# A change to a kernel

A Trainium2 kernel in Tile. Each change is traced through the code before it is run; then its result is given, and at the end why.

## The inputs

From the reference program:

~~~python
D_MODEL = 1024
BATCH = 1
SEQ = 256
DEPTH = 1
CTX_LEN = 256
GRID_W = 64
EPS = 1e-6
N_MOD = 9
D_FF = 2816
M_HEADS = 4
M_HD = 128
M_W = M_HEADS * M_HD
CONV_W = 3
CHUNK = 128
POOL_WINDOWS = (2, 4, 8, 16)
POOL_GROUPS = len(POOL_WINDOWS)
POOL_W = 512
POOL_GW = POOL_W // POOL_GROUPS
MIX_W = M_W + POOL_W
M_COLS = 3 * M_W + 4 * M_HEADS
IN_COLS = M_COLS + POOL_W
DEPTH_2 = 2
CHUNK_2 = 64
Q_BLOCK = 128
N_BRANCHES = 3
BRANCH_WIDTH = 512
SB_HEADS = 8
SB_HEAD_DIM = BRANCH_WIDTH // SB_HEADS
CONV_CHANNELS = BRANCH_WIDTH
CONV_WIDTH = 31
GLA_HEADS = 4
GLA_KEY_DIM = BRANCH_WIDTH // 2
GLA_VALUE_DIM = BRANCH_WIDTH
GLA_HEAD_K = GLA_KEY_DIM // GLA_HEADS
GLA_HEAD_V = GLA_VALUE_DIM // GLA_HEADS
GLA_GATE_RANK = 16
GLA_GATE_TAU = 16.0
NORM_EPS = 1e-6
IN_WIDTHS = (
    BRANCH_WIDTH, BRANCH_WIDTH, BRANCH_WIDTH,
    2 * CONV_CHANNELS,
    GLA_KEY_DIM, GLA_KEY_DIM, GLA_VALUE_DIM,
    GLA_VALUE_DIM,
    GLA_GATE_RANK,
    N_BRANCHES * D_MODEL,
)
def setup_inputs(seed=0):
    out = dict(first_inputs(seed))
    for name, value in second_inputs(seed + 1).items():
        if name != "x":
            out[name + "_2"] = value
    return out
def setup_inputs(seed=0):
    import zlib
    import numpy as np
    out = dict(_drawn_inputs(seed))
    spreads = {}
    factors = {'conv_b': 3.141,
     'i_bias': 6.059,
     'head_norm': 2.898,
     'conv_ln_b_2': 5.466,
     'gla_b_alpha_2': 8.0}
    for name, (base, spread) in spreads.items():
        noise = np.random.default_rng([zlib.crc32(name.encode()), seed]).standard_normal(out[name].shape)
        drawn = base * np.exp(spread * noise) if base else spread * noise
        out[name] = __import__('jax').numpy.asarray(drawn.astype(out[name].dtype))
    for name, factor in factors.items():
        out[name] = (out[name] * factor).astype(out[name].dtype)
    return out
~~~

## The kernel

This version passes the check below. Parts that the changes do not touch are left out, as marked.

~~~python
# ... lines 1 to 5 stand in the diff
F32 = mybir.dt.float32
F32R = mybir.dt.float32r
AF = mybir.ActivationFunctionType
ALU = mybir.AluOpType
PSUM = bass.MemoryType.PSUM
P = 128
D = 1024
KD = 8
NF = 22
HD = 512
NEG = -1.0e30
PIECE = 1024
NA = 16
C_ID, C_TRI, C_NEG, C_GT, C_MEAN, C_IND, C_END = 0, 128, 256, 384, 512, 640, 642
class Builder:
    def __init__(self, ctx, tc, nc, a):
        self.ctx, self.tc, self.nc, self.a = ctx, tc, nc, a
        self.cst = ctx.enter_context(tc.tile_pool(name="cst", bufs=1))
        self.b2 = None
        self.last_norm = None
        self.pair = []
# ... lines 27 to 36 stand in the diff
        t = (pool or self.cst).tile(shape, F32, name="l_" + name)
        self.nc.sync.dma_start(out=t, in_=self.a[name] if src is None else src)
        return t
    def bank(self, tag="s"):
        return self.pp.tile([P, HD], F32, tag=tag, name="ps" + tag)
    def pieces(self, ctx, n):
        self.wh = ctx.enter_context(self.tc.tile_pool(name="wh", bufs=n, side="right", reuse_waits="tile"))
    def chunk(self, src, n, w):
        raw = self.wp.tile([P, PIECE], F32, tag="raw", name="raw")
        r = raw[:, :n * w].rearrange("p (a b) -> p a b", b=w)
        self.last_dma = self.nc.sync.dma_start(out=r, in_=src)
        return r
# ... lines 49 to 52 left out
    def split(self, src, n, w, pool=None, slots=None):
        out = []
        m = PIECE // w
        for j0 in range(0, n, m):
            nr = min(m, n - j0)
            raw = self.chunk(src[:, j0:j0 + nr], nr, w)
            if slots:
                hi, lo = slots.pop(0)
            else:
                hi, lo = [(pool or self.wh).tile([P, PIECE], F32R, tag=q, name=q) for q in ("hi", "lo")]
            h, l = [q[:, :nr * w].rearrange("p (a b) -> p a b", b=w) for q in (hi, lo)]
            self.hilo(h, l, raw)
            out += [(h[:, i], l[:, i]) for i in range(nr)]
        return out
    def mm3(self, out, st, mv, first, last):
        mm = self.nc.tensor.matmul
        mm(out=out, lhsT=st[0], rhs=mv[0], start=first, stop=False)
        mm(out=out, lhsT=st[0], rhs=mv[1], start=False, stop=False)
# ... lines 71 to 77 stand in the diff
        nc.vector.tensor_scalar(out=m[:, :width], in0=ss, scalar1=c / n, scalar2=c * 1e-6,
                                op0=ALU.mult, op1=ALU.add)
        r = self.sm.tile([P, 4], F32, tag="rs", name="rs")
        nc.gpsimd.tensor_tensor(out=r[:, :width], in0=m[:, :width], in1=self.mhalf[:, :width],
                                op=ALU.pow)
        return r[:, :width]
    def sq(self, src, acc, scale=1.0):
        j = self.sm.tile([P, HD], F32, tag="junk", bufs=1, name="junk")
        self.nc.scalar.activation(out=j[:, :src.shape[-1]], in_=src, func=AF.Square, scale=scale, accum_out=acc)
    def sq_half(self, src, ss, hf, c=1.0):
        self.sq(src, ss[:, hf:hf + 1], 1.0 / (32.0 * c))
        if hf == 0:
            self.nc.vector.tensor_scalar(out=ss[:, 0:1], in0=ss[:, 0:1], scalar1=1e-6 / (c * c), scalar2=None, op0=ALU.add)
    def rstd2(self, ss):
        m = self.sm.tile([P, 4], F32, tag="ms", name="ms")[:, 0:1]
        self.nc.vector.tensor_tensor(out=m, in0=ss[:, 0:1], in1=ss[:, 1:2], op=ALU.add)
# ... lines 94 to 96 left out
    def transposes(self, ps, src, n):
        for i in range(n):
            b = slice(i * P, i * P + P)
            self.nc.tensor.transpose(ps[:, b], src[:, b], self.ident)
# ... lines 101 to 103 left out
    def stats(self, z, hf, ss, grow, c):
        self.sq_half(z, ss, hf, c)
        if self.b2:
            y = self.b2.tile([P, HD], F32, tag="yz", bufs=4, name="yz")
        elif hf == 0:
            if not self.pair:
                t = self.md.tile([P, D], F32, tag="mraw", bufs=2, name="yz")
                self.pair = [t[:, HD:], t[:, :HD]]
            y = self.pair.pop()
        else:
            y = self.sm.tile([P, HD], F32, tag="y", bufs=3, name="yz")
        self.nc.vector.tensor_tensor(out=y, in0=z, in1=grow[:, hf * HD:hf * HD + HD], op=ALU.mult)
        return y
    def residual(self, y, ss, x, norm=True, gpre=None):
# ... lines 118 to 120 left out
        hs = (slice(0, HD), slice(HD, D))
        for hf, s in enumerate(hs):
            nc.vector.scalar_tensor_tensor(out=x[:, s], in0=y[hf], scalar=r, in1=x[:, s],
                                           op0=ALU.mult, op1=ALU.add)
# ... lines 125 to 129 left out
        if self.b2 is None:
            y = [self.mp.tile([P, HD], F32, tag="xs", bufs=2, name="xs") for _ in hs]
        for hf, s in enumerate(hs):
# ... lines 133 to 145 left out
    def pre_g(self, y, h, t):
        for hf in range(2):
# ... lines 148 to 150 left out
            ks = slice(4 * hf, 4 * hf + 4)
            ts = slice(t * P, t * P + P)
            self.hilo(h[0][:, ks, ts], h[1][:, ks, ts], v)
    def pre_mod(self, xs, A, S, i, h, t):
        for hf in range(2):
            ps = self.bank()
            self.transposes(ps, xs[hf], 4)
            v = ps.rearrange("p (k t) -> p k t", t=P)
            ks = slice(4 * hf, 4 * hf + 4)
            ts = slice(t * P, t * P + P)
            tmp = self.sm.tile([P, 4, P], F32, tag="y", bufs=3, name="tmp")
            for q in range(4):
                k = 4 * hf + q
                self.affine(hf, tmp[:, q], v[:, q], A, S, k, i)
            self.hilo(h[0][:, ks, ts], h[1][:, ks, ts], tmp)
    def affine(self, on_dve, out, src, A, S, k, i):
        nc = self.nc
        sc, sh = A[:, k, i:i + 1], S[:, k, i:i + 1]
        if on_dve:
            nc.vector.tensor_scalar(out=out, in0=src, scalar1=sc, scalar2=sh, op0=ALU.mult, op1=ALU.add)
        else:
# ... lines 172 to 177 stand in the diff
            tmp = self.sm.tile([P, HD], F32, tag="y", bufs=3, name="tmp")
            for i in (1, 0):
                c = slice(256 * (1 - i), 256 * (2 - i))
                self.affine(k % 2, tmp[:, c], ps[:, c], A, S, k, i)
            self.hilo(h[0][:, k], h[1][:, k], tmp)
    def ffn_a(self, pool, wa, h, T, side=iter(()), rate=1, late=None, wx=None):
        fs = range(2 if late else 4 if wx else 0, NF)
        def room():
            out = []
            for tag, n in ([("ga", NA), ("gb", NF - NA)] if T > 256 else [("g", NF)]):
                hi, lo = [pool.tile([P, n, T], F32R, tag=tag + q, name=tag + q) for q in ("_hi", "_lo")]
                out += [(hi[:, f], lo[:, f]) for f in range(n)]
            return out, hi, lo
        if wx:
            g, ghi, glo = room()
            w = []
            for gu, p in enumerate((None, wx)):
                with (self.tc.issue_after(self.first_norm.ins) if gu else ExitStack()):
                    w.append([x for c in range(2) for x in
                              self.split(wa[2 * gu + c].rearrange("p (k j) n -> p k (j n)", j=4), 4, HD, p)])
            for t in range(2):
                ts = slice(t * P, t * P + P)
                ps = [self.bank("g") for _ in range(2)]
                for gu in range(2):
                    for k in range(KD):
                        if gu and k == 4:
                            self.flush()
                        self.mm3(ps[gu], [h[0][:, k, ts], h[1][:, k, ts]], w[gu][k], k == 0, k == KD - 1)
                gt = self.silu_mul(ps, HD)
                pt = self.bank()
                self.transposes(pt, gt, 4)
# ... lines 209 to 229 stand in the diff
            for gu in range(2):
                for k in range(KD):
                    self.mm3(ps[gu], w[KD * gu + k], [h[0][:, k], h[1][:, k]], k == 0, k == KD - 1)
                if rate > 1:
                    next(side, None)
            self.gated(ps, g[f], T)
            for _ in range(1 if rate == 1 else rate - 2):
                next(side, None)
        for _ in side:
            pass
        return g
    def silu_mul(self, ps, T):
        nc = self.nc
        sg = self.sm.tile([P, HD], F32, tag="y", bufs=3, name="y")
        nc.scalar.activation(out=sg[:, :T], in_=ps[0], func=AF.Silu)
        g = self.sm.tile([P, HD], F32, tag="y", bufs=3, name="g")
# ... lines 246 to 249 left out
    def down(self, wb, s, nf, NT, tail, grow, c, done, pool=None, slots=None):
# ... lines 251 to 253 left out
        while nt < len(steps) and sum(n for _, _, n in steps[-nt - 1:]) <= tail:
            nt += 1
        z = [[None, None] for _ in range(NT)]
        ss = [self.sm.tile([P, 2], F32, tag=f"ss{t}", name="ss") for t in range(NT)]
        def run(t, hf, f, n, w):
            if f == 0:
                z[t][hf] = self.bank("s" if NT == 4 and hf else "g")
            ts = slice(t * P, t * P + P)
            for q in range(n):
                self.mm3(z[t][hf], [v[:, ts] for v in s[f + q]], w[q], f + q == 0, f + q == nf - 1)
# ... lines 264 to 269 left out
        def get(hf, f, n, slots):
            return hf, f, n, self.split(wb[hf][:, f:f + n], n, HD, pool, slots)
        for st in steps[:len(steps) - nt]:
            w = get(*st, None)
            for t in range(NT):
                run(t, *w)
        if callable(slots):
            slots = slots()
        ws = [get(*st, slots) for st in steps[len(steps) - nt:]]
        for t in range(NT):
            for i, w in enumerate(ws):
# ... lines 281 to 307 stand in the diff
    def mod_sums(self, blk, accs):
        nc = self.nc
        for k in range(KD):
            c = self.md.tile([P, D], F32, tag="mraw", bufs=2, name="mraw")
            nc.sync.dma_start(out=c, in_=self.a["wmod"][blk // 3, :, k])
            for i, acc in enumerate(accs):
                sc = self.sT[:, k, i:i + 1]
                if k == 0:
                    nc.vector.tensor_scalar(out=acc, in0=c, scalar1=sc, scalar2=None, op0=ALU.mult)
# ... lines 317 to 333 stand in the diff
            if j:
                self.one_plus(dst[:, :, :n], g, slice(0, KD))
    def mod_rows(self, g, tiles):
        nc = self.nc
        yield from self.mod_sums(3 * g + 2, tiles)
        for hf in range(2):
            s = slice(hf * HD, hf * HD + HD)
            b = self.sm.tile([P, HD], F32, tag="y", bufs=3, name="brow")
            nc.sync.dma_start(out=b[0:1], in_=self.a["bgate"][g:g + 1, s])
            for t in tiles:
                nc.vector.tensor_tensor(out=t[0:1, s], in0=t[0:1, s], in1=b[0:1], op=ALU.add)
            pss = []
            for t in tiles:
                hi, lo = [self.sm.tile([P, HD], F32R, tag="y", bufs=3, name="row" + q) for q in "hl"]
                self.hilo(hi, lo, t[:, s])
                pss.append(self.bank())
                nc.tensor.matmul(out=pss[-1], lhsT=self.nones, rhs=hi, start=True, stop=False)
                nc.tensor.matmul(out=pss[-1], lhsT=self.nones, rhs=lo, start=False, stop=True)
            npo = self.sm.tile([P, HD], F32, tag="y", bufs=3, name="npo")
            nc.sync.dma_start(out=npo, in_=self.a["npost1"][g:g + 1, s].to_broadcast([P, HD]))
            for t, ps in zip(tiles, pss):
                nc.vector.scalar_tensor_tensor(out=t[:, s], in0=ps, scalar=-1.0, in1=npo, op0=ALU.mult, op1=ALU.mult)
            yield
    def block1(self):
        nc, tc, a = self.nc, self.tc, self.a
# ... lines 359 to 366 stand in the diff
        self.mp = st.enter_context(tc.tile_pool(name="mp", bufs=1))
        st2 = ExitStack()
# ... lines 369 to 374 stand in the diff
        stg = ExitStack()
        gp = stg.enter_context(tc.tile_pool(name="gp", bufs=1))
        self.md = stg.enter_context(tc.tile_pool(name="md", bufs=1))
        for q in ("_hi", "_lo"):
            gp.tile([P, NF - NA, 512], F32R, tag="gb" + q, name="first")
        xs = gp.tile([P, 4, D], F32, tag="ga_hi", name="xs")
        for t in range(4):
            s2 = self.sm.tile([P, 2], F32, tag="s2", name="s2")
# ... lines 383 to 392 stand in the diff
        with stg:
            def mods():
                with tc.issue_after(self.last_dma.ins):
                    self.scb = [self.bcast("gr0%d" % i, a["cc"][i:i + 1], self.mp) for i in range(2)]
                    for t in self.scb:
                        nc.scalar.activation(out=t, in_=t, func=AF.Silu)
                    g1 = self.mod_cols(1, 2)
                    for _ in range(2):
                        next(g1)
                        yield
                yield from g1
                yield from self.mod_cols(2, 1)
                rows.extend(self.mp.tile([P, D], F32, tag="gr0%d" % i, name="grow") for i in range(2))
                yield from self.mod_rows(0, rows[:2])
# ... lines 407 to 413 stand in the diff
                i = 0 if t >= 2 else 1
                xs = self.residual(z, ss, toks[t])
                self.pending.append(lambda: self.pre_mod(xs, A1, S1, i, h, t))
            def room():
                free.extend(self.slots(gp.tile([P, 8192], F32R, tag="ga_hi", name="wxh")) +
                            self.slots(gp.tile([P, 6144], F32R, tag="ga_lo", name="wxl")))
                return free
            free = []
            self.down(a["fb0"], g, NF, 4, 6, [grc0, grc0, grx0, grx0], 0.5, done, None, room)
            w = self.split(a["wi1"][0], KD, HD, None, free)
            vps = []
            for t in range(4):
# ... lines 426 to 428 left out
                for k in range(KD):
                    ts = slice(t * P, t * P + P)
                    self.mm3(vps[t], [h[0][:, k, ts], h[1][:, k, ts]], w[k], k == 0, k == KD - 1)
# ... lines 432 to 434 left out
        with tc.tile_pool(name="m1", bufs=1) as mp1, tc.tile_pool(name="m1r", bufs=2) as mr1:
            mix = self.mixer1(hp, mp1, mr1, h, vps)
        self.open_b2()
        def done(t, z, ss):
            xs = self.residual(z, ss, self.x[t])
            self.pending.append(lambda: self.pre_mod(xs, A2, S2, 0, h, t))
        h = self.new_h(self.b2, 256)
        with tc.tile_pool(name="wx1", bufs=1, reuse_waits="tile") as wx:
# ... lines 443 to 446 left out
        grx2 = self.b2.tile([P, D], F32, tag="grow", name="grow")
        with tc.tile_pool(name="md", bufs=2, reuse_waits="tile") as self.md:
# ... lines 449 to 451 left out
    def ffn(self, i, h, grow, nxt, side=iter(())):
        with ExitStack() as st:
            gp = st.enter_context(self.tc.tile_pool(name="g2", bufs=1, reuse_waits="tile"))
            wx = st.enter_context(self.tc.tile_pool(name="wx", bufs=6, reuse_waits="tile"))
            g = self.ffn_a(gp, self.a["fa%d" % i], h, 256, side, wx=wx)
            h = self.new_h(self.b2, 256) if nxt else None
            self.down(self.a["fb%d" % i], g, NF, 2, 10, [grow, grow], 0.5, self.chain2(nxt, grow, h), wx)
        return h
    def chain2(self, nxt, grow, h):
        gpre = None
        if nxt:
            gpre = self.bcast("gpre", self.a["npre2"][nxt[0], nxt[1]:nxt[1] + 1], self.b2)
        def done(t, z, ss):
            r = self.residual(z, ss, self.x[t], nxt is not None, gpre)
            if nxt:
# ... lines 467 to 470 left out
    def bcast(self, name, src, pool, n=D):
        t = pool.tile([P, n], F32, tag=name, name=name)
        self.nc.sync.dma_start(out=t, in_=src.to_broadcast([P, n]))
        return t
    def dump(self, name, tiles):
        if name in self.a:
            for t, s in enumerate(tiles):
                self.nc.sync.dma_start(out=self.a[name][t * P:(t + 1) * P], in_=s)
    def mixer1(self, hp, mp, mr, h, vps):
        nc, tc, a = self.nc, self.tc, self.a
        mm = nc.tensor.matmul
        LAT = slice(256, 512)
        ALL = slice(0, 512)
        hk = lambda k, s: [h[0][:, k, s], h[1][:, k, s]]
        cw = self.load("conv1_w", [P, 4, 3], mp)
        cb = self.load("conv1_b", [P, 4], mp)
        wq = mp.tile([P, 4, P], F32, tag="wq", name="wq")
        nc.sync.dma_start(out=wq, in_=a["wq1"])
        wk = self.load("wk1", [P, 4, P], mp)
        gb = self.load("gbias", [P, 1], mp)
        mk = self.load("masks1", [P, 2 * P], mp)
# ... lines 492 to 496 left out
        qT = self.mp.tile([P, D], F32, tag="cx0", name="qT").rearrange("p (h t) -> p h t", h=4)
        kT = self.mp.tile([P, D], F32, tag="cx1", name="kT").rearrange("p (h t) -> p h t", h=4)
        kn = mp.tile([P, 4, 4, P], F32, tag="kn", name="kn")
        og = self.mp.tile([P, D], F32, tag="gr00", name="og").rearrange("p (t e) -> p t e", t=2)
        up = mp.tile([P, 2, HD], F32, name="u_pool")
        hn = self.bcast("hn", a["hnorm"], mp, HD)
        psc = self.load("poolsc", [P, 4], mp)
        mix = [t[:, :, 0:256] for t in h]
        def natural(grp, toks, evac):
            w = self.split(a["wi1"][grp], KD, HD)
            for t in toks:
                ps = self.bank("g")
                for k in range(KD):
                    self.mm3(ps, hk(k, slice(t * P, t * P + P)), w[k], k == 0, k == KD - 1)
                evac(t, ps)
                yield
        def main():
            wg = self.split(a["wg1"], KD, P)
            for t in range(4):
                nc.scalar.copy(out=v1[:, t, :, 0:128], in_=vps[t].rearrange("p (h e) -> p h e", h=4))
                yield
            pg = self.bank("g")
            for k in range(KD):
                self.mm3(pg, wg[k], hk(k, ALL), k == 0, k == KD - 1)
            for q in range(2):
                b0 = 64 * q
                nc.vector.tensor_scalar(out=IF[0:32, q], in0=pg[b0:b0 + 32], scalar1=gb[b0:b0 + 32],
                                        scalar2=None, op0=ALU.add)
                nc.vector.tensor_scalar(
                    out=IF[32:64, q].rearrange("p (s t) -> p s t", s=2),
                    in0=pg[b0 + 32:b0 + 64].rearrange("p (s t) -> p s t", s=2)[:, :, ::-1],
                    scalar1=gb[b0 + 32:b0 + 64], scalar2=None, op0=ALU.add)
            yield
            for m in range(4):
                w = self.split(a["wi1u"][m // 2][:, 8 * (m % 2):8 * (m % 2) + 8], KD, P)
                ps = self.bank("g")
                for k in range(KD):
                    self.mm3(ps, w[k], hk(k, ALL), k == 0, k == KD - 1)
                conv_head(m, ps)
                yield
        def rest():
            yield from natural(2, (2, 3), lambda t, ps: nc.scalar.copy(out=up[:, t - 2], in_=ps))
            yield from pool()
            with tc.issue_after(lasts[-1].ins):
                yield from natural(1, (2, 3), lambda t, ps: nc.scalar.activation(
                    out=og[:, t - 2], in_=ps, func=AF.Tanh, scale=0.5))
        def conv_head(m, ps):
            u = mr.tile([P, 2, 258], F32, tag="A", name="upad")
            nc.gpsimd.memset(u[:, :, 0:1], 0.0)
            nc.gpsimd.memset(u[:, :, 257:258], 0.0)
            nc.scalar.copy(out=u[:, :, 1:257], in_=ps.rearrange("p (s t) -> p s t", s=2))
            acc = mr.tile([P, 2, 256], F32, tag="B", name="cacc")
            nc.vector.tensor_scalar(out=acc, in0=u[:, :, 0:256], scalar1=cw[:, m, 0:1],
                                    scalar2=cb[:, m:m + 1], op0=ALU.mult, op1=ALU.add)
            for j in (1, 2):
                nc.vector.scalar_tensor_tensor(out=acc, in0=u[:, :, j:j + 256], scalar=cw[:, m, j:j + 1],
                                               in1=acc, op0=ALU.mult, op1=ALU.add)
            u = mr.tile([P, 512], F32, tag="uT", bufs=1, name="uT")
            a2 = acc.rearrange("p s t -> p (s t)")
            with tc.issue_after(lasts[-1].ins):
                nc.scalar.activation(out=u, in_=a2, func=AF.Tanh, scale=0.5)
            nc.vector.scalar_tensor_tensor(out=u, in0=u, scalar=1.0, in1=a2, op0=ALU.add, op1=ALU.mult)
# ... lines 559 to 568 left out
        def mlstm():
# ... lines 570 to 577 left out
            nc.vector.scalar_tensor_tensor(out=t1, in0=Fg, scalar=0.0, in1=t0, op0=ALU.min, op1=ALU.subtract)
            b = mp.tile([64, 512], F32, name="bcum")
            nc.vector.tensor_tensor_scan(out=b, data0=rst[:, 0], data1=t1, initial=0.0,
                                         op0=ALU.mult, op1=ALU.add)
            e = t1
            nc.vector.tensor_tensor(out=e, in0=Ig, in1=b, op=ALU.subtract)
            M = t0.rearrange("p (c t) -> p c t", c=4)
            nc.vector.tensor_tensor_scan(out=t0, data0=rst[:, 1], data1=e, initial=NEG,
                                         op0=ALU.add, op1=ALU.max)
# ... lines 587 to 589 left out
            for c in range(4):
                nc.vector.tensor_scalar(out=M[:, c], in0=M[:, c], scalar1=m[:, c:c + 1], scalar2=None, op0=ALU.max)
                nc.vector.tensor_tensor(out=m[:, c + 1:c + 2], in0=b3[:, c, 127:128], in1=M[:, c, 127:128], op=ALU.add)
# ... lines 593 to 596 left out
            nc.vector.tensor_tensor(out=rs[:, 2:4].rearrange("p s (c t) -> p (s c) t", c=2),
                                    in0=e.rearrange("p (c t) -> p c t", c=4),
                                    in1=M[:, :, 127:128].to_broadcast([64, 4, P]), op=ALU.subtract)
            nc.vector.tensor_tensor(out=rs[:, 4].rearrange("p (c t) -> p c t", c=2),
                                    in0=m[:, 2:4, None].to_broadcast([64, 2, P]), in1=M[:, 2:4], op=ALU.subtract)
            nc.vector.scalar_tensor_tensor(out=rs[:, 5], in0=b[:, LAT], scalar=-1.0, in1=Mf[:, LAT],
                                           op0=ALU.mult, op1=ALU.subtract)
            ao = mp.tile([64, 4], F32, name="ao")
            nc.vector.tensor_tensor(out=ao, in0=m[:, 0:4], in1=M[:, :, 127], op=ALU.subtract)
# ... lines 606 to 613 left out
            nc.scalar.copy(out=rn[32:64], in_=rs[32:64, :, ::-1])
# ... lines 615 to 637 left out
            for hd in range(4):
# ... lines 639 to 658 left out
                pss = {}
# ... lines 660 to 713 left out
            for c in range(2):
# ... lines 715 to 721 left out
                hi, lo = mix[0][:, 4:8, cs], mix[1][:, 4:8, cs]
# ... lines 723 to 736 left out
                dT = mr.tile([P, 2, 258], F32, tag="A", name="dT")[:, 0, :256]
# ... lines 738 to 748 left out
    def block2(self, l, h, last):
# ... lines 750 to 753 left out
        with tc.tile_pool(name="m2", bufs=1) as mp, tc.tile_pool(name="m2r", bufs=2) as mr:
# ... lines 755 to 765 left out
    def mixer2(self, l, mp, mr, h):
# ... lines 767 to 774 left out
        wn, ws = a["w2n"][l], a["w2s"][l]
# ... lines 776 to 795 left out
        def natural(col, n, evac, tmajor=False):
            pv = [self.bank("g")[:, :n] for _ in range(2)]
            src = wn[:, KD * col:KD * (col + n)].rearrange("p (k n) -> p k n", n=n)
# ... lines 799 to 887 left out
        def stick():
# ... lines 889 to 891 left out
            def first(i, q):
                sp = mr.tile([P, 384], F32, tag="sp", name="sp")
                ex = mr.tile([P, 384], F32, tag="ex", bufs=3, name="ex")
# ... lines 895 to 901 left out
                nc.vector.scalar_tensor_tensor(out=sp, in0=ps[:, :384], scalar=0.0, in1=ex, op0=ALU.max, op1=ALU.add)
                return i, q, ps, sp, ex
            def second(i, q, ps, sp, ex):
                mm(out=ps[:, :384], lhsT=self.cc[:, C_TRI:C_TRI + P], rhs=sp, start=False, stop=False,
                   skip_group_check=True)
                mm(out=ps[:, P:256], lhsT=self.cc[:, C_NEG:C_NEG + P], rhs=sp[:, 256:384], start=False, stop=True,
# ... lines 908 to 913 left out
                for q in range(2):
                    hs = slice((2 * i + q) * 64, (2 * i + q) * 64 + 64)
# ... lines 916 to 930 left out
        def linear():
            Ss = [[mp.tile([P, 256], F32, tag=f"S{n}{p}", name="S") for p in range(2)] for n in range(2)]
# ... lines 933 to 936 left out
            for t in range(2):
# ... lines 938 to 942 left out
                nc.vector.tensor_tensor(out=la, in0=ps, in1=bal, op=ALU.add)
# ... lines 944 to 946 left out
                nc.vector.scalar_tensor_tensor(out=la, in0=la, scalar=0.0, in1=l1, op0=ALU.min, op1=ALU.subtract)
                lds.append((la, l2))
            yield
            for t, (la, l2) in enumerate(lds):
                ps = self.bank()
                mm(out=ps[:, :256], lhsT=self.cc[:, C_GT:C_GT + P], rhs=la, start=True, stop=True)
                for p in range(2):
                    mm(out=ps[:, 256 + 2 * p:258 + 2 * p], lhsT=la[:, p * P:p * P + P],
                       rhs=self.cc[:, C_IND:C_IND + 2], start=True, stop=True)
# ... lines 956 to 962 left out
            for t in range(2):
                po = self.bank()
                for n in range(2):
                    kd = mr.tile([P, 256], F32, tag="kd", name="kd")
                    nc.vector.scalar_tensor_tensor(out=kd, in0=gk[:, t], scalar=self.cc[:, C_IND + n:C_IND + n + 1],
                                                   in1=lds[t], op0=ALU.mult, op1=ALU.mult)
                    cur, old = Ss[n], Ss[1 - n]
                    for p in range(2):
# ... lines 971 to 973 left out
                        for q in range(2):
                            rr, cs = slice(64 * q, 64 * q + 64), slice(P * q, P * q + P)
                            nc.vector.scalar_tensor_tensor(out=cur[p][rr, cs], in0=old[p][rr, cs],
                                                           scalar=lams[t][rr, p, n:n + 1], in1=ps[rr, cs],
                                                           op0=ALU.mult, op1=ALU.add)
# ... lines 979 to 986 left out
                for hd in range(4):
                    hs = slice(hd * P, hd * P + P)
# ... lines 989 to 993 left out
        with ExitStack() as after:
            for ins in lasts.values():
                after.enter_context(tc.issue_after(ins.ins))
            for dh in range(2):
                gs = slice(4 * dh, 4 * dh + 4)
                nc.scalar.activation(out=gt[:, gs], in_=gt[:, gs], func=AF.Tanh, scale=0.5)
                if dh == 0:
# ... lines 1001 to 1008 left out
                    for t in range(2):
# ... lines 1010 to 1012 left out
                        ts = slice(t * P, t * P + P)
                        self.hilo(br[2][0][:, :, ts], br[2][1][:, :, ts], ps.rearrange("p (k t) -> p k t", t=P))
                    nc.scalar.activation(out=gt[:, 16:20], in_=gt[:, 16:20], func=AF.Tanh, scale=0.5)
                else:
                    for g in (1, 2):
                        gs = slice(8 * g + 4, 8 * g + 8)
                        nc.scalar.activation(out=gt[:, gs], in_=gt[:, gs], func=AF.Tanh, scale=0.5)
        mT = (mp.tile([P, KD, 256], F32R, tag="qz", name="mg_hi"), mp.tile([P, KD, 256], F32R, tag="gs", name="mg_lo"))
        for dh in range(2):
            acc = mp.tile([P, 4, 256], F32, tag="macc", name="macc")
            for g in range(3):
                w = self.split(a["wbr"][l, g, dh], 4, HD)
                for i in range(4):
                    k = 4 * dh + i
                    ms = slice(i * P, i * P + P)
                    ps = self.bank("g")[:, :256]
                    for q in range(4):
                        self.mm3(ps, [w[q][0][:, ms], w[q][1][:, ms]], [br[g][0][:, q], br[g][1][:, q]], q == 0, q == 3)
                    dst = acc[:, i]
                    if g:
                        dst = mr.tile([P, 256], F32, tag="mtmp", name="mtmp")
                    nc.vector.scalar_tensor_tensor(out=dst, in0=gt[:, 8 * g + k], scalar=1.0, in1=ps,
                                                   op0=ALU.add, op1=ALU.mult)
                    if g:
                        nc.vector.tensor_tensor(out=acc[:, i], in0=acc[:, i], in1=dst, op=ALU.add)
                    if g == 2:
                        nc.scalar.activation(out=mT[0][:, k], in_=acc[:, i], func=AF.Copy, scale=0.5)
                        nc.vector.scalar_tensor_tensor(out=mT[1][:, k], in0=acc[:, i], scalar=0.5,
                                                       in1=mT[0][:, k].bitcast(F32), op0=ALU.mult, op1=ALU.subtract)
        return mT
    def interleave(self, main, sides):
        live = list(sides)
        def step(i):
            for sd in list(live):
                st, gen, rate = sd
                if i is None or st <= i:
                    for _ in range(rate):
                        try:
                            next(gen)
# ... lines 1052 to 1054 left out
        for i, _ in enumerate(main):
# ... lines 1056 to 1058 left out
    def open_b2(self):
        self.b2 = self.ctx.enter_context(self.tc.tile_pool(name="b2", bufs=1, side="right", reuse_waits="tile"))
        self.rid = self.b2.tile([P, P], F32R, name="rid")
        self.nc.vector.tensor_copy(out=self.rid, in_=self.ident)
        self.rmask = self.b2.tile([P, 384], F32R, name="rmask")
        m2 = self.sm.tile([P, HD], F32, tag="y", bufs=3, name="m2")[:, :384]
        self.nc.sync.dma_start(out=m2, in_=self.a["masks2"])
        self.nc.vector.tensor_copy(out=self.rmask, in_=m2)
    def start2(self):
# ... lines 1068 to 1071 left out
        for t in range(2):
# ... lines 1073 to 1075 left out
                self.sq_half(self.x[t][:, hf * HD:hf * HD + HD], s2, hf)
            r = self.rstd2(s2)
            xg = [self.b2.tile([P, HD], F32, tag="yz", bufs=4, name="yz") for _ in range(2)]
            for hf in range(2):
                s = slice(hf * HD, hf * HD + HD)
                self.first_norm = self.nc.vector.scalar_tensor_tensor(out=xg[hf], in0=self.x[t][:, s], scalar=r, in1=gpre[:, s],
                                                    op0=ALU.mult, op1=ALU.mult)
            self.pre_g(xg, h, t)
# ... lines 1084 to 1089 stand in the diff
        self.nones = self.cst.tile([P, P], F32R, name="nones")
        nc.vector.tensor_copy(out=self.nones, in_=self.cc[:, C_NEG:C_NEG + P])
        self.eps = self.cst.tile([P, 1], F32, name="eps")
        nc.gpsimd.memset(self.eps, 1e-6)
# ... lines 1094 to 1103 stand in the diff
                h = b.block2(l, h, l == 1 or "b21" not in parts)
        if parts[-1] == "b1":
            b.dump("out", b.x)
def _pool_matrix():
    import numpy as np
    n, gw = 256, 64
    out = np.zeros((4, n, n), np.float64)
    for g, win in enumerate((2, 4, 8, 16)):
        def mean(m):
            lo, hi = win // 2, win - 1 - win // 2
            r = np.zeros((m, m))
            for t in range(m):
                s, e = max(t - lo, 0), min(t + hi, m - 1)
# ... lines 1117 to 1119 left out
    return np.ascontiguousarray(out.transpose(2, 0, 1).reshape(2, 128, 4, n).transpose(1, 0, 2, 3)).astype(np.float32)
def _consts():
    import numpy as np
    c = np.zeros((128, C_END), np.float32)
    i = np.arange(128)
    r, q = i[:, None], i[None, :]
    c[:, C_ID:C_ID + 128] = np.eye(128)
    c[:, C_TRI:C_TRI + 128] = -1.0 * (r >= q)
    c[:, C_NEG:C_NEG + 128] = -1.0
# ... lines 1129 to 1133 left out
    m1 = np.concatenate([np.where(r <= q, 0.0, NEG), np.where(r >= q, 0.0, NEG)], 1)
    m2 = np.concatenate([m, np.zeros((128, 128)), m], 1)
    return c, m1.astype(np.float32), m2.astype(np.float32)
def _resets():
    import numpy as np
# ... lines 1139 to 1141 left out
def pack(d):
    import numpy as np
    d = {k: np.asarray(v) for k, v in d.items()}
    f = np.float32
    o = {"poolA": _pool_matrix(), "resets": _resets()}
    o["cst"], o["masks1"], o["masks2"] = _consts()
    o["x"], o["ctx"] = d["x"][0], d["ctx"][0]
    ct = np.zeros((128, 8, 32), f)
    ct[:, :, 0] = d["c"][0].reshape(8, 128).T
    ct[:, :, 1] = d["c_ctx"].reshape(8, 128).T
    o["cT"] = ct
# ... lines 1153 to 1159 stand in the diff
    o["bcol"] = bb[:, :2].reshape(6, 8, 128).transpose(2, 0, 1)
    o["bgate"], o["npost1"] = bb[:, 2], d["norm_post"][0]
    o["npre1"] = d["norm_pre"][0].reshape(3, 8, 128).transpose(2, 0, 1)
    def gate_up(wg, wu):
        w = np.stack([wg, wu], 0).reshape(2, 8, 128, NF, 128)
        return w.transpose(3, 2, 0, 1, 4).reshape(NF, 128, 16, 128)
    def downp(w):
        n = w.shape[0] // 128
        return w.reshape(n, 128, 2, 512).transpose(2, 1, 0, 3)
    fi, fo = d["ffn_w_in"][0], d["ffn_w_out"][0]
    for i in range(2):
# ... lines 1171 to 1177 stand in the diff
            n = "ffn%d_" % (i + 1)
            o["fa%d" % j] = gate_up(d[n + "w_gate_2"][l], d[n + "w_up_2"][l])
            o["fb%d" % j] = downp(d[n + "w_down_2"][l])
    for i in range(1, 6):
        v = o["fa%d" % i] = o["fa%d" % i].copy()
        w = v[:4].reshape(4, 128, 2, 2, 4, 128).transpose(2, 3, 1, 4, 0, 5)
        v[:4] = w.reshape(4, 128, 16, 128)
    w = d["w_in"][0]
    def actp(w):
        return w.reshape(8, 128, -1).transpose(1, 0, 2)
# ... lines 1188 to 1197 left out
    o["conv1_w"] = d["conv_w"][0].reshape(3, 4, 128).transpose(2, 1, 0)
    o["conv1_b"] = d["conv_b"][0].reshape(4, 128).T
# ... lines 1200 to 1202 left out
    o["poolsc"] = d["pool_scale"][0].reshape(4, 128).T
    o["hnorm"] = d["head_norm"][0][None]
    w2 = d["w_in_2"]
    def tiles(w):
        n = w.shape[1] // 128
        return w.reshape(8, 128, n // 2, 2, 128).transpose(2, 1, 3, 0, 4).reshape(n // 2, 128, 16, 128)
    nat, stat = [], []
    for l in range(2):
        v = w2[l]
        kl = np.concatenate([v[:, 2816:3072], v[:, 4096:4112]], 1)
        nat.append(np.concatenate([actp(q).reshape(128, -1)
# ... lines 1214 to 1218 left out
    o["conv2_w"] = d["conv_w_2"].reshape(2, 31, 4, 128).transpose(0, 3, 2, 1)
    o["conv2_v"] = np.stack([d[n].reshape(2, 4, 128).transpose(0, 2, 1)
# ... lines 1221 to 1223 left out
    o["wbr"] = d["w_branch_2"].reshape(2, 3, 4, 128, 2, 512).transpose(0, 1, 4, 3, 2, 5)
    o["w_out2"] = np.stack([downp(d["w_out_2"][l]) for l in range(2)], 0)
    return {k: np.ascontiguousarray(v) for k, v in o.items()}
def kernel(**inputs):
    import concourse.bacc as _bacc
    from concourse.bass_utils import run_bass_kernel_spmd as _run
# ... lines 1230 to 1235 left out
    a["out"] = nc.dram_tensor("out_0_dram", (256, D), F32, kind="ExternalOutput").ap()
# ... lines 1237 to 1239 left out
    return r.results[0]["out_0_dram"].reshape(1, 256, D)
~~~

## The check

Each version is built for the chip and then run in the instruction-level simulator with its race detector on. The run must end, and the outputs must be finite and agree with the reference within bounds. A version can fail by a data race, a semaphore race, a deadlock, NaN or inf, wrong values, a read of memory that it has not written, or a refusal by the build. The simulator fills memory that was never written with NaN and refuses most reads of bytes that still belong to an earlier tile. Tile gives a tile its slot at its first write; tiles of one tag take their slots in the order in which the code first writes them, while other ready work may be reordered; a deadlock over slots is found when the kernel is built. The race detector takes semaphore waits and drains, with what follows from them, as order. Queue order serves between TensorE's matmuls and transposes, except in the row-tile case below; on another engine it does not order a compute instruction's write after an earlier compute instruction's read, whatever the distance. It also counts as data races, when nothing orders them, two engines on one PSUM bank and 32-partition quadrant, reads included; two matmuls from different row tiles of one tiling mode into one bank and quadrant; and two Pool instructions in which different Q7 cores both read or both write the same 16 partitions, the cores being counted from each operand's start partition. A wait on an engine's compute instruction covers its earlier compute instructions. Most reads of SBUF or PSUM bytes last written under another tensor's name are refused, padding included.

## Change 1, to the kernel above

~~~diff
--- before.py
+++ after.py
@@ -1,5 +1,5 @@
 from contextlib import ExitStack
-from itertools import chain
+from itertools import chain, islice
 import concourse.bass as bass
 import concourse.tile as tile
 from concourse import mybir
@@ -27,10 +27,8 @@
         self.pending = []
         self.sm = ctx.enter_context(tc.tile_pool(name="sm", bufs=2))
         self.pp = ctx.enter_context(tc.tile_pool(name="pp", bufs=4, space=PSUM))
-        self.cc = self.load("cst", [P, C_END])
         self.mhalf = self.cst.tile([P, 4], F32, name="mhalf")
         nc.gpsimd.memset(self.mhalf, -0.5)
-        self.ident = self.cc[:, C_ID:C_ID + P]
         self.x = [self.cst.tile([P, D], F32, name=f"x{t}") for t in range(2)]
         self.wp = ctx.enter_context(tc.tile_pool(name="wp", bufs=4, side="right", reuse_waits="tile"))
     def load(self, name, shape, pool=None, src=None):
@@ -71,7 +69,7 @@
         mm(out=out, lhsT=st[1], rhs=mv[0], start=False, stop=last)
     def hilo(self, hi, lo, src):
         self.nc.scalar.copy(out=hi, in_=src)
-        self.nc.vector.tensor_tensor(out=lo, in0=src, in1=hi.bitcast(F32), op=ALU.subtract)
+        self.last_hilo = self.nc.vector.tensor_tensor(out=lo, in0=src, in1=hi.bitcast(F32), op=ALU.subtract)
     def rstd(self, ss, n, width, c=1.0):
         nc = self.nc
         m = self.sm.tile([P, 4], F32, tag="ms", name="ms")
@@ -172,6 +170,7 @@
             nc.scalar.activation(out=out, in_=src, func=AF.Identity, scale=sc, bias=sh)
     def pre_mod_all(self, xs, A, S, h, ks):
         for k in ks:
+            yield
             ps = self.bank()
             for t in range(4):
                 self.nc.tensor.transpose(ps[:, t * P:t * P + P], xs[t][:, k * P:k * P + P], self.ident)
@@ -209,21 +208,25 @@
                 self.hilo(ghi[:, 0:4, ts], glo[:, 0:4, ts], pt.rearrange("p (f t) -> p f t", f=4))
         if late:
             pss = [[self.bank("g")[:, :T] for _ in range(2)] for _ in range(2)]
-            for hf in range(2):
-                if hf:
+            def quarter(q):
+                return self.split(wa[q // 2][:, 8 * (q % 2):8 * (q % 2) + 8], 8, P)
+            nxt = quarter(0)
+            for q in range(4):
+                w = nxt
+                if q == 3:
+                    for _ in late:
+                        pass
                     g = room()[0]
-                ws = [self.split(wa[f][:, 8 * hf:8 * hf + 8], 8, P) for f in range(2)]
-                for f, w in enumerate(ws):
+                for f in range(2):
+                    if f and q < 3:
+                        nxt = quarter(q + 1)
                     for gu in range(2):
-                        for q in range(4):
-                            k = 4 * hf + q
-                            self.mm3(pss[f][gu], w[4 * gu + q], [h[0][:, k], h[1][:, k]], k == 0, k == KD - 1)
-                            if q % 2:
-                                next(late, None)
-                    if hf:
+                        for k in (2 * q, 2 * q + 1):
+                            next(late, None)
+                            self.mm3(pss[f][gu], w[4 * f + 2 * gu + k % 2], [h[0][:, k], h[1][:, k]],
+                                     k == 0, k == KD - 1)
+                    if q == 3:
                         self.gated(pss[f], g[f], T)
-                for _ in late:
-                    pass
         for f in fs:
             ps = [self.bank("g")[:, :T] for _ in range(2)]
             w = self.split(wa[f], 16, P)
@@ -281,27 +284,29 @@
                 if i == len(ws) - 1:
                     self.flush()
                 run(t, *w)
-    def mod_first(self, hf):
+    def mod_first(self, q):
         nc = self.nc
         ps = self.bank()
-        for k in range(KD):
-            c = self.chunk(self.a["wmod0"][hf, :, 2 * k:2 * k + 2], 2, HD)
-            for j in range(2):
-                nc.tensor.matmul(out=ps[32 * j:32 * j + 32], lhsT=self.sT[:, k], rhs=c[:, j],
-                                 start=k == 0, stop=k == KD - 1)
-            yield
-        R = self.mp.tile([64, HD], F32, tag="modR", name="modR")
-        nc.scalar.copy(out=R, in_=ps[:64])
+        for k in range(0, KD, 2):
+            c = self.chunk(self.a["wmod0"][q, :, 2 * k:2 * k + 4], 4, 256)
+            for i in range(4):
+                j = i % 2
+                nc.tensor.matmul(out=ps[32 * j:32 * j + 32, :256], lhsT=self.sT[:, k + i // 2], rhs=c[:, i],
+                                 start=k + i // 2 == 0, stop=k + i // 2 == KD - 1)
+            yield
+        R = self.mp.tile([64, 256], F32, tag="modR", name="modR")
+        nc.scalar.copy(out=R, in_=ps[:64, :256])
         ps = self.bank()
-        for q in range(4):
-            nc.tensor.transpose(ps[:, 64 * q:64 * q + 64], R[:, P * q:P * q + P], self.ident[:64, :64])
-        v = ps[:, :256].rearrange("p (q j r) -> p q j r", q=4, j=2)[:, :, :, 0:2]
+        for i in range(2):
+            nc.tensor.transpose(ps[:, 64 * i:64 * i + 64], R[:, P * i:P * i + P], self.ident[:64, :64])
+        v = ps[:, :128].rearrange("p (q j r) -> p q j r", q=2, j=2)[:, :, :, 0:2]
         A, S = self.AS[0]
-        ks = slice(4 * hf, 4 * hf + 4)
+        ks = slice(2 * q, 2 * q + 2)
         for dst, j in ((S, 0), (A, 1)):
             nc.vector.tensor_tensor(out=dst[:, ks], in0=v[:, :, j], op=ALU.add,
-                                    in1=self.bcol[:, j, ks, None].to_broadcast([P, 4, 2]))
+                                    in1=self.bcol[:, j, ks, None].to_broadcast([P, 2, 2]))
         self.one_plus(A[:, ks], 0, ks)
+        yield
     def one_plus(self, A, j, ks):
         self.nc.vector.scalar_tensor_tensor(
             out=A, in0=A, scalar=1.0, in1=self.npre1[:, j, ks, None].to_broadcast(A.shape), op0=ALU.add, op1=ALU.mult)
@@ -317,17 +322,46 @@
                 else:
                     nc.vector.scalar_tensor_tensor(out=acc, in0=c, scalar=sc, in1=acc, op0=ALU.mult, op1=ALU.add)
             yield
+    def mod_tile(self, src, dst, k, n):
+        w = self.md.tile([P, D], F32, tag="mraw", bufs=2, name="mraw")
+        self.nc.sync.dma_start(out=w, in_=src)
+        for i in range(n):
+            out = w if i == n - 1 else self.mp.tile([P, D], F32, tag="gr10", name="junk")
+            self.nc.vector.scalar_tensor_tensor(out=out, in0=w, scalar=1.0, in1=self.scb[i], op0=ALU.mult,
+                                                op1=ALU.mult, accum_out=dst[:, k, i:i + 1])
+    def mod_first_dve(self, q):
+        nc = self.nc
+        t = self.mp.tile([P, D], F32, tag="gr10", name="acc")
+        acc = (t[:, :HD], t[:, HD:])
+        for k in range(0, KD, 2):
+            c = self.chunk(self.a["wmod0"][q, :, 2 * k:2 * k + 4], 4, 256)
+            for n in range(2):
+                v = c[:, 2 * n:2 * n + 2].rearrange("p a b -> p (a b)")
+                for i in range(2):
+                    sc = self.sT[:, k + n, i:i + 1]
+                    if k + n == 0:
+                        nc.vector.tensor_scalar(out=acc[i], in0=v, scalar1=sc, scalar2=None, op0=ALU.mult)
+                    else:
+                        nc.vector.scalar_tensor_tensor(out=acc[i], in0=v, scalar=sc, in1=acc[i], op0=ALU.mult, op1=ALU.add)
+                yield
+        ps = self.bank()
+        for b in range(4):
+            for i in range(2):
+                nc.tensor.matmul(out=ps[:, 2 * b + i:2 * b + i + 1], lhsT=acc[i][:, b * P:b * P + P],
+                                 rhs=self.cc[:, C_NEG:C_NEG + 1], start=True, stop=True)
+        v = ps[:, :8].rearrange("p (j q r) -> p j q r", j=2, q=2)
+        A, S = self.AS[0]
+        ks = slice(2 * q, 2 * q + 2)
+        for dst, j in ((S, 0), (A, 1)):
+            nc.vector.tensor_tensor(out=dst[:, ks], in0=self.bcol[:, j, ks, None].to_broadcast([P, 2, 2]),
+                                    in1=v[:, j], op=ALU.subtract)
+        self.one_plus(A[:, ks], 0, ks)
     def mod_cols(self, g, n):
         nc = self.nc
         for j in range(2):
             dst = self.AS[g][1 - j]
             for k in range(KD):
-                w = self.md.tile([P, D], F32, tag="mraw", bufs=2, name="mraw")
-                nc.sync.dma_start(out=w, in_=self.a["wmodT"][2 * g - 2 + j, k])
-                for i in range(n):
-                    out = w if i == n - 1 else self.mp.tile([P, D], F32, tag="gr10", name="junk")
-                    nc.vector.scalar_tensor_tensor(out=out, in0=w, scalar=1.0, in1=self.scb[i], op0=ALU.mult,
-                                                   op1=ALU.mult, accum_out=dst[:, k, i:i + 1])
+                self.mod_tile(self.a["wmodT"][2 * g - 2 + j, k], dst, k, n)
                 yield
             nc.vector.tensor_tensor(out=dst[:, :, :n], in1=self.bcol[:, 2 * g + j, :, None].to_broadcast([P, KD, n]),
                                     in0=dst[:, :, :n], op=ALU.add)
@@ -359,8 +393,6 @@
         st = ExitStack()
         whs = ExitStack()
         self.pieces(whs, 2)
-        self.npre1 = self.load("npre1", [P, 3, KD])
-        self.bcol = self.load("bcol", [P, 6, KD])
         self.sT = self.load("cT", [P, KD, 32])
         self.AS = [[self.cst.tile([P, KD, 2], F32, name=f"mod{q}{g}") for q in "as"] for g in range(3)]
         nc.scalar.activation(out=self.sT, in_=self.sT, func=AF.Silu)
@@ -369,6 +401,12 @@
         hp = st2.enter_context(tc.tile_pool(name="hp", bufs=1))
         cx = [self.mp.tile([P, D], F32, tag=f"cx{t}", name=f"cx{t}") for t in range(2)]
         toks = cx + self.x
+        m0, m1 = self.mod_first(0), self.mod_first(1)
+        for _ in islice(m0, 4):
+            pass
+        self.consts()
+        self.npre1 = self.load("npre1", [P, 3, KD])
+        self.bcol = self.load("bcol", [P, 6, KD])
         for t in range(4):
             nc.sync.dma_start(out=toks[t], in_=(a["ctx"] if t < 2 else a["x"])[(t % 2) * P:(t % 2 + 1) * P])
         h = self.new_h(hp, 512)
@@ -383,10 +421,18 @@
             for hf in range(2):
                 self.sq_half(toks[t][:, hf * HD:hf * HD + HD], s2, hf)
             nc.vector.tensor_scalar(out=xs[:, t], in0=toks[t], scalar1=self.rstd2(s2), scalar2=None, op0=ALU.mult)
-        def start(hf):
-            yield from self.mod_first(hf)
-            self.pre_mod_all([xs[:, t] for t in range(4)], *self.AS[0], h, range(4 * hf, 4 * hf + 4))
-        for _ in start(0):
+        def quarter(q):
+            return self.pre_mod_all([xs[:, t] for t in range(4)], *self.AS[0], h, (2 * q, 2 * q + 1))
+        def late():
+            yield from m1
+            m2, m3 = self.mod_first_dve(2), self.mod_first(3)
+            yield from islice(m2, 2)
+            yield from quarter(1)
+            yield from m2
+            yield from m3
+            yield from quarter(2)
+            yield from quarter(3)
+        for _ in chain(m0, islice(m1, 1), quarter(0)):
             pass
         A1, S1 = self.AS[1]
         A2, S2 = self.AS[2]
@@ -407,7 +453,7 @@
                 rows.append(self.mp.tile([P, D], F32, tag="gr10", name="grow"))
                 yield from self.mod_rows(1, rows[2:])
             rows = []
-            g = self.ffn_a(gp, a["fa0"], h, 512, mods(), 3, start(1))
+            g = self.ffn_a(gp, a["fa0"], h, 512, mods(), 3, late())
             grx0, grc0, grx1 = rows
             h = self.new_h(hp, 512)
             def done(t, z, ss):
@@ -1084,6 +1130,8 @@
         return h
     def consts(self):
         nc = self.nc
+        self.cc = self.load("cst", [P, C_END])
+        self.ident = self.cc[:, C_ID:C_ID + P]
         self.rowsel = self.cst.tile([64, 8], F32, name="rowsel")
         nc.vector.tensor_copy(out=self.rowsel.rearrange("p (d r) -> p d r", d=2),
                               in_=self.ident[:64, :64].rearrange("p (d r) -> p d r", d=2)[:, :, 0:4])
@@ -1094,10 +1142,10 @@
 def build(tc, nc, a, parts=("b1", "b20", "b21")):
     with ExitStack() as ctx:
         b = Builder(ctx, tc, nc, a)
-        b.consts()
         if "b1" in parts:
             h = b.block1()
         else:
+            b.consts()
             h = b.start2()
         for l in range(2):
             if "b2%d" % l in parts:
@@ -1153,7 +1201,7 @@
     W, B = d["w_mod"][0], d["b_mod"][0]
     o["cc"] = np.stack([d["c"][0], d["c_ctx"]], 0)
     wb = W.reshape(1024, 9, 1024)
-    o["wmod0"] = W[:, :2048].reshape(8, 128, 2, 2, 512).transpose(3, 1, 0, 2, 4).reshape(2, 128, 16, 512)
+    o["wmod0"] = W[:, :2048].reshape(8, 128, 2, 4, 256).transpose(3, 1, 0, 2, 4).reshape(4, 128, 16, 256)
     o["wmod"] = wb[:, 2::3].reshape(8, 128, 3, 1024).transpose(2, 1, 0, 3)
     o["wmodT"] = wb[:, [3, 4, 6, 7]].transpose(1, 2, 0).reshape(4, 8, 128, 1024)
     bb = B.reshape(3, 3, 1024)
@@ -1171,7 +1219,8 @@
         o["fa%d" % i] = gate_up(fi[i][:, :2816], fi[i][:, 2816:])
         o["fb%d" % i] = downp(fo[i])
     v = o["fa0"] = o["fa0"].copy()
-    v[:2] = v[:2].reshape(2, 128, 2, 2, 4, 128).transpose(0, 1, 3, 2, 4, 5).reshape(2, 128, 16, 128)
+    u = v[:2].reshape(2, 128, 2, 4, 2, 128).transpose(3, 1, 0, 2, 4, 5).reshape(2, 2, 128, 8, 128)
+    v[:2] = u.transpose(0, 2, 1, 3, 4).reshape(2, 128, 16, 128)
     for l in range(2):
         for i in range(2):
             j = 2 + 2 * l + i
~~~

### Trace

1. The hunks in order.
   - Imports: `islice`.
   - `__init__`: the `cst` load and `self.ident` move into `consts()`.
   - `hilo`: keeps `last_hilo`.
   - `pre_mod_all`: a `yield` before each k.
   - `ffn_a`, late branch: four k-quarters instead of two halves, one `next(late, None)` before each `mm3`; tags hi/lo, four "g" banks, `h`.
   - `mod_first(q)`: 256 columns per call, chunks of 4 x 256, `modR` is [64, 256], one extra `yield` at the end.
   - `mod_tile`: factored out of `mod_cols`.
   - `mod_first_dve`: new, using tag `gr10` in `mp`, the raw tag and one "s" bank.
   - `block1`: `npre1` and `bcol` load later, `consts()` runs after four trips of `m0`, and `late()` replaces `start(1)`.
   - `build`: `consts()` is called only for the other branch.
   - `pack`: `wmod0` becomes (4,128,16,256) and `fa0[:2]` is reordered.

2. Does anything use `self.ident`, `self.cc`, `npre1` or `bcol` before they exist? `islice(m0, 4)` takes the yields at k = 0, 2, 4, 6, and stops without a fifth pull. Those trips use only `self.sT`, the raw chunks and a bank. The `transpose(... self.ident[:64, :64])` runs when `chain(m0, ...)` resumes, after `self.consts()` and both loads. `self.mp` is opened before `hp`, so `modR` has its pool. In the other branch `b.consts()` precedes `start2()`. Closed.

3. Does `wmod0` match `mod_first`? The axes (k, p, j, q, n) become (q, p, k, j, n), so row 2k+j. For trip k the slice `2 * k:2 * k + 4` holds (k,0), (k,1), (k+1,0), (k+1,1), and the code takes `j = i % 2` and `self.sT[:, k + i // 2]`. At k = 6 the slice is 12:16. Start is set for i = 0 and 1 at k = 0, once per j, and stop at k + i//2 = 7. The two groups sit on partitions 0–31 and 32–63 of one bank. The Trainium skill's page on PSUM says groups in different quadrants of one bank are independent, so neither start clears the other. Closed.

4. Evacuation: `R` is [64, 256], and two transposes fill 128 columns. `"p (q j r)"` with q=2, j=2 gives r=32, and rows 0:2 are kept. `dst[:, ks]` is [P, 2, 2] with `ks` = 2q..2q+1. Shapes and indices agree.

5. `mod_first_dve(2)`: `v` is [P, 512], columns 256j+n. `acc[0]` and `acc[1]` are the halves of one `gr10` tile, written at k+n = 0 before they are accumulated. Eight matmuls give ps column 2b+i for block b = 2j+q', summed over partitions against the -1 column of `C_NEG`. Every one has start and stop, so a clear of the written bits loses nothing. `bcol - ps` restores the sign, and only one VectorE input is in PSUM. Junk users of `gr10` come from `mods()`, advanced only in the later `for f in fs` loop. Closed.

6. `fa0`: (f,p,gu,q,kk,n) is transposed to (q,p,f,gu,kk,n), index 4f+2gu+kk in quarter q. The reader uses `w[4 * f + 2 * gu + k % 2]` with `wa[q // 2][:, 8 * (q % 2):...]`. They agree. `split(…, 8, P)` makes one piece of 1024, and `w` plus `nxt` hold both hi/lo slots of `self.pieces(whs, 2)`. The piece after that is written only when f = 1 of the following quarter is reached, when the older piece's last reads are already issued. No cycle.

7. Banks: four "g" for `pss`. Tag "s" holds `m0`'s two, `m1`'s open one, then those of quarter(0); each older one but `m1`'s is evacuated before the next request. `m1`'s open bank is third: fourth and fifth are quarter(0), sixth is `m1`'s transposes after its `R` copy, so its last use comes before the seventh request. Closed.

8. Does each k of `h` exist when the late branch reads it? `quarter(0)` is exhausted before `ffn_a`, so k = 0, 1 are written. The rest depends on the yields of `late()`. `m1` has five yields, one already taken, leaving four (#1–4). `islice(m2, 2)` is #5–6. `quarter(1)` yields before k = 2 and before k = 3 (#7–8). `m2` has 4 x 2 = 8 yields, of which six remain (#9–14). `m3` gives 4 + 1 (#15–19). `quarter(2)` is #20–21 and `quarter(3)` is #22–23.

9. The consumer pulls 2 (f) x 2 (gu) x 2 (k) = 8 times per q.
   - q = 0: pulls 1–8, reading k = 0, 1. After pull 8, k = 2 is done and the generator stands before k = 3.
   - q = 1: pull 9 finishes k = 3, then runs into `m2`; its `mm3` reads k = 2 afterwards. In order.
   - q = 2: pull 17 advances `m3` to its third chunk. The next line is `self.mm3(pss[f][gu], ..., [h[0][:, k], h[1][:, k]], ...)` with k = 4.

10. Who has written `h[0][:, 4]` by then? Only `pre_mod_all` over `quarter(2)`, since `hilo(h[0][:, k], h[1][:, k], tmp)` for k = 4 runs on pull 21 and for k = 5 on pull 22. Pulls 17–20 therefore issue four `mm3` calls, on k = 4, 5, 4, 5 for f = 0, whose operands have no earlier writer. Could a drain close it? `for _ in late: pass` stands under `if q == 3`, one quarter too late. Could scheduling close it? Tile derives dependencies from program order: a read issued first becomes something the later write waits for, so the write cannot move ahead.

11. What do those bytes hold? `h = self.new_h(hp, 512)` is fresh, in `hp`, opened near the start; its tile has its slot from the k = 0 write, and columns k = 4, 5 have had no write in this kernel. `new_h` itself is left out, but the printed calls show no fill of `h`. The fill there is NaN, and the product would carry it into `pss[0]`, then `gated`, then all later stages. The later write is ordered after the read, so no race arises.

12. q = 3 is sound: `late` is drained first, then `room()` takes the `ga_hi` slot from `xs` after its last transposes. The last pulls are harmless through the `None` default.

13. Weighing: one fault, certain on every schedule, is the read of `h[:, 4]` and `h[:, 5]` at q = 2 before `quarter(2)` runs, because `yield from m3` (five yields) stands before it. The NaN in the sums is its consequence, so a never-written read is met first; a report of NaN is the nearest alternative. The forecast is a failure by reading unwritten memory.

Verdict before the run: it reads memory that it has not written, or goes out of bounds (chance of passing: 4 in 100).

### Result

The version read memory that it had not written, or went out of bounds.

~~~text
RuntimeError: Attempt to read data for sbuf tensor h_hi_132 (id: 28) accessed memory that's uninitialized
~~~

## Trying a fix

Steps 8 to 11 found it: `h_hi_132` in the message is the high tile of `h`, read at k = 4 on pull 17, while `quarter(2)` stands behind the five yields of `m3`. Those pages of `h` must be written first.

~~~diff
--- before.py
+++ after.py
@@ -430,6 +430,6 @@
             yield from quarter(1)
             yield from m2
+            yield from quarter(2)
             yield from m3
-            yield from quarter(2)
             yield from quarter(3)
         for _ in chain(m0, islice(m1, 1), quarter(0)):
~~~

`quarter(2)` now yields as #15 and #16: pull 16 writes k = 4 and pull 17 writes k = 5, before their first reads. Its modulation columns come from `m2`, already finished. `m3` and `quarter(3)` stay in order at #17 to #23 and are drained before k = 6 is read. The "s" ring gains no request, and `m3` holds its bank over fewer others. What remains is a second fault in the reordered weights, which the early stop may have hidden. Chance of passing: 88 in 100.

The patched version passed the check.

The run confirms that moving `quarter(2)` ahead of `m3` cures the fault, in the simulator and not on a chip. No order beyond the need is added; the four quarters, the prefetch and `mod_first_dve` all stay. The forecast's "`m3` holds its bank over fewer others" is false: in neither order does another "s" request fall between the two of `m3`. The pass also removes the doubt over the reordered weights.

## Why change 1 failed

The rule is that a reader must be issued after its writer; it follows from the code, and the runs confirm it. Before the change, `for _ in late: pass` ended each half and so drained `start(1)` before k = 4 to 7 were read. On a chip the matmuls would use whatever bytes lie there (not run).

The trace in hindsight. Steps 8 to 10 decided it, and their counts hold. Step 11 rested on the left-out body of `new_h`; the message settles that the tile has no fill covering the bytes read. It also settles step 13's doubt between a refused read and a later NaN. Step 12's soundness at q = 3 was not tested by the first run, which stopped earlier; the patched version runs through that quarter and passes. No second fault was named, and none showed.

To carry over. When a generator that writes a tile piece by piece is advanced by a consumer's `next` calls, number its yields and the consumer's pulls, and check that each piece is written by the last pull that stands before its first read, especially where a drain has moved to a later quarter.
